# A change to a kernel

A Trainium2 kernel in raw Bass. Each change is traced through the code before it is run; then its result is given, and at the end why.

## The inputs

From the reference program:

~~~python
D_MODEL = 1024
BATCH = 1
SEQ = 512
DEPTH = 2
GRID_W = 64
CTX_LEN = 256
SSD_HEADS = 16
SSD_HEAD_DIM = 64
SSD_INNER = SSD_HEADS * SSD_HEAD_DIM
SSD_GROUPS = 2
SSD_STATE = 128
SSD_CONV = 5
SSD_CHUNK = 128
SSD_XBC = SSD_INNER + 2 * SSD_GROUPS * SSD_STATE
HG_HEADS = 8
HG_DK = 128
HG_DV = D_MODEL // HG_HEADS
HG_INNER_K = HG_HEADS * HG_DK
HG_INNER_V = HG_HEADS * HG_DV
HG_CHUNK = 64
IN_SIZES = (SSD_INNER, SSD_XBC, 2 * SSD_HEADS, HG_INNER_K, 2 * HG_INNER_K, HG_INNER_V, HG_INNER_V)
IN_TOTAL = sum(IN_SIZES)
MIX_OUT = SSD_INNER + HG_INNER_V
CONF_KERNEL = 31
D_FF = 2816
FFN_CONV = 3
N_EVEN = (DEPTH + 1) // 2
N_ODD = DEPTH // 2
ALPHA = (2 * DEPTH) ** 0.25
BETA = (8 * DEPTH) ** -0.25
EPS = 1e-5
F32 = jnp.float32
_first_inputs = first_inputs
_narrow_inputs = first_inputs
DEPTH_2 = 1
HEAD_DIM = 64
NSA_HEADS = 6
NSA_KV_HEADS = 2
NSA_GROUP = NSA_HEADS // NSA_KV_HEADS
RWKV_HEADS = 4
MOBA_HEADS = 6
D_NSA = NSA_HEADS * HEAD_DIM
CMP_LEN = 32
BIG = 1e9
def setup_inputs(seed=0):
    out = dict(first_inputs(seed))
    for name, value in second_inputs(seed + 1).items():
        if name != "x":
            out[name + "_2"] = value
    return out
def setup_inputs(seed=0):
    import zlib
    import numpy as np
    out = dict(_drawn_inputs(seed))
    spreads = {}
    factors = {'ssd_d': 8.0, 'nsa_cmp_pos_2': 2.858}
    for name, (base, spread) in spreads.items():
        noise = np.random.default_rng([zlib.crc32(name.encode()), seed]).standard_normal(out[name].shape)
        drawn = base * np.exp(spread * noise) if base else spread * noise
        out[name] = jnp.asarray(drawn.astype(out[name].dtype))
    for name, factor in factors.items():
        out[name] = (out[name] * factor).astype(out[name].dtype)
    return out
~~~

## The kernel

This version passes the check below. Parts that the changes do not touch are left out, as marked.

~~~python
from contextlib import ExitStack, contextmanager
import numpy as np
import concourse.bass as bass
from concourse import mybir
F32 = mybir.dt.float32
F32R = mybir.dt.float32r
U32 = mybir.dt.uint32
ALU = mybir.AluOpType
ACT = mybir.ActivationFunctionType
AX_X = mybir.AxisListType.X
P = 128
D = 1024
DT = D // P
SEQ = 512
# ... lines 15 to 19 left out
D_FF = 2816
# ... lines 21 to 23 left out
SSD_HEADS = 16
# ... lines 25 to 29 left out
SSD_K = 5
HG_HEADS = 8
MIX_AT = {}
at = 0
for part, size in (("z", SSD_IN), ("xbc", SSD_XBC), ("dt", 2 * SSD_HEADS), ("q", D), ("f", 2 * D), ("v", D), ("g", D)):
    MIX_AT[part] = at
    at += size
CONF_K = 31
CHUNK = 128
# ... lines 39 to 41 left out
NORM_EPS = 1e-6
# ... lines 43 to 47 left out
TT = SEQ // P
AT2 = {}
at = 0
for part, size in (("q", 384), ("kc", 128), ("vc", 128), ("ks", 128), ("vs", 128), ("kw", 128), ("vw", 128), ("gt", 18),
                   ("rw", 896), ("mq", 384), ("mk", 384), ("mv", 384)):
# ... lines 53 to 56 left out
ALWAYS = len(CONST)
# ... lines 58 to 72 left out
COL_AT = {}
at = 0
for name, (rows, length) in COLS.items():
# ... lines 76 to 104 left out
    for name, (rows, length) in COLS.items():
# ... lines 106 to 109 left out
LINE = 256
class Core:
    def __init__(self, nc, ctx):
        self.nc = nc
        self.stages = self.rooms = 0
        self.banks = [ctx.enter_context(nc.psum_tensor(f"bank{i}", [P, SEQ], F32)) for i in range(8)]
        self.const_sb = ctx.enter_context(nc.sbuf_tensor("const_sb", [P, ALWAYS, P], F32, align_bytes=LINE))
        self.some = {}
        self.cols_sb = ctx.enter_context(nc.sbuf_tensor("cols_sb", [P, N_COLS], F32))
        ctx.enter_context(nc.sbuf_tensor("arena", [P, ARENA // 4], F32, side="right", align_bytes=LINE))
# ... lines 120 to 131 left out
    def const(self, name):
        return self.const_sb[:, CONST_AT[name], :] if CONST_AT[name] < ALWAYS else self.some[name]
# ... lines 134 to 146 left out
    def col(self, name, tile, row=0):
# ... lines 148 to 150 left out
    def room(self, side=None, **shapes):
        self.rooms += 1
        n = self.rooms
        with ExitStack() as ctx:
            yield [ctx.enter_context(self.nc.sbuf_tensor(f"{name}_{n}", shape, F32, side=side, align_bytes=LINE)) for name, shape in shapes.items()]
# ... lines 156 to 169 left out
    def some_parts(self, **shapes):
        self.rooms += 1
        n = self.rooms
        with ExitStack() as ctx:
            yield [ctx.enter_context(self.nc.sbuf_tensor(f"{name}_{n}", shape, F32R, align_bytes=LINE)) for name, shape in shapes.items()]
    @contextmanager
    def stage(self, *names):
        self.stages += 1
        with self.nc.cleanup_on_exit():
            sems = [self.nc.alloc_semaphore(f"{n}_{self.stages}") for n in names]
# ... lines 180 to 189 left out
def three_passes(pe, bank, weights, acts, start, stop):
    pe.matmul(bank, weights[0], acts[0], start=start, stop=False)
    pe.matmul(bank, weights[0], acts[1], start=False, stop=False)
    return pe.matmul(bank, weights[1], acts[0], start=False, stop=stop)
def fill(pe, core, bank, count):
    for _ in range(count):
        pe.matmul(bank[:, :], core.const("ident"), core.const_sb[:, 0:TT, :].rearrange("p n q -> p (n q)"), start=True, stop=True)
def split_half(dve, slab, high, low, half, count, high_done, low_done):
    kt = slab.shape[1]
# ... lines 199 to 202 left out
def gemm(core, name, weights, acts, spans, out, tiles, unroll, bias=None, func=ACT.Identity, more=None,
         at=None, extra=(), dve_behind=None, act_behind=None, scale=lambda u: 1.0, also=()):
    kt = weights.shape[0] // P
# ... lines 206 to 212 left out
    at = at or (lambda tile: tile * P)
    with core.room(**{f"{name}_ring": [P, rings, kt, P]}) as (ring,), \
# ... lines 215 to 218 left out
        halves = [slice(0, kt // 2), slice(kt // 2, kt)]
        def bank(u, n):
            return core.banks[u * len(spans) + n][:, 0:spans[n][1]]
        def taken(k, n):
            start, size = spans[n]
            if isinstance(acts, list):
                source, at, start = acts[n], k, 0
            else:
                source, at = (more, k - DT) if more and k >= DT else (acts, k)
# ... lines 228 to 302 left out
def gemm_tokens(core, name, weights, acts, tiles, out, slabs, beside=None):
    w = weights if len(weights.shape) == 3 else weights.rearrange("(k p) f -> p k f", p=P)
    kt = w.shape[1]
# ... lines 306 to 308 left out
    def tokens(part, k, t):
        source, t = (sources[0], t) if t < TT else (sources[1], t - TT)
# ... lines 311 to 358 left out
class LayerFeed:
    def __init__(self, core, x, parts, form, scale, bias, func=ACT.Identity, stats=None):
        self.rstd, self.mean = stats or (core.banks[6][:, :], core.banks[7][:, :])
        self.x, self.parts, self.form, self.scale, self.bias, self.func = x, parts, form, scale, bias, func
    names = ["scaled", "centered", "formed", "fed_high", "fed"]
    take_at = {3: 0, 5: 1, 7: 2}
    def dve(self, dve, scaled, centered, formed, fed_high, fed, take_low=None):
        x, form = self.x, self.form
        def center(k):
# ... lines 368 to 389 left out
    def act(self, act, scaled, centered, formed, fed_high, fed, take_high=None):
        for k in range(DT):
# ... lines 392 to 394 left out
            act.activation(self.form[:, k % 2, :], self.x[:, k, :], self.func, scale=self.scale(k), bias=self.bias(k))\
               .then_inc(formed, 1)
            act.activation(self.parts[0][:, k, :], self.x[:, k, :], self.func, scale=self.scale(k), bias=self.bias(k))\
# ... lines 398 to 400 left out
class RootFeed:
    def __init__(self, core, x, parts, form, gain, rstd=None):
        self.rstd = core.banks[6][:, :] if rstd is None else rstd
        self.x, self.parts, self.form, self.gain = x, parts, form, gain
    names = ["formed", "fed_high", "fed"]
    def dve(self, dve, formed, fed_high, fed):
        def low(k):
            dve.wait_ge(fed_high, k + 1)
            dve.tensor_tensor(self.parts[1][:, k, :], self.form[:, k % 2, :], self.parts[0][:, k, :].bitcast(F32), ALU.subtract)\
# ... lines 410 to 422 left out
class PlainFeed:
# ... lines 424 to 426 left out
    def dve(self, dve, fed_high, fed):
        for k in range(DT):
            dve.wait_ge(fed_high, k + 1)
            dve.tensor_tensor(self.parts[1][:, k, :], self.x[:, k, :], self.parts[0][:, k, :].bitcast(F32), ALU.subtract).then_inc(fed, 1)
# ... lines 431 to 433 left out
def closing(core, name, weights, acts, x, gate=None, center=True, eps=EPS, ahead=0, nxt=None, source=None, feed=None, rest=None, sq=None, lead=None,
            slots=3):
    kt = weights.shape[0] // P
    w = weights.rearrange("(k p) f -> p k f", p=P)
    per = kt if kt <= 8 else kt // 2
    bounds, units, pieces, piece_of = [], [], [], {}
    for t in range(DT):
        first = min(max(ahead - t * kt, 0), kt)
        if first:
            bounds.append((t, 0, first, True))
        bounds += [(t, k0, min(k0 + per, kt), False) for k0 in range(first, kt, per)]
    if lead:
        bounds[1], bounds[2] = bounds[2], bounds[1]
    for t, k0, k1, prepared in bounds:
        if prepared:
            units.append((t, k0, k1, None))
        else:
            piece_of[len(pieces)] = len(units)
            units.append((t, k0, k1, len(pieces)))
            pieces.append((t, k0, k1))
    ends = {t: max(u for u, unit in enumerate(units) if unit[0] == t) for t in range(DT)}
    early = [u for u, unit in enumerate(units) if unit[3] is None]
# ... lines 456 to 462 stand in the diff
    names += lead.names if lead else []
    rows = {f"{name}_ring": [P, 2, per, P], f"{name}_shift": [P, SEQ], f"{name}_stat": [P, 7, TT], f"{name}_eps": [P, 1]}
    if sq is None:
        rows[f"{name}_sq"] = [P, 2, SEQ]
    with core.room(**rows) as (ring, shift, stat, eps_col, *own), \
# ... lines 468 to 475 stand in the diff
        feed_sems = extra[:len(feed.names)] if feed else []
        rest_sems = extra[len(feed_sems):] if rest else []
# ... lines 478 to 484 stand in the diff
                t, k0, k1 = pieces[n]
                if n >= 2 + ready:
                    sp.wait_ge(piece_low, n - 1 - ready)
                sp.dma_start(ring[:, n % 2, 0:k1 - k0], w[:, k0:k1, t * P:(t + 1) * P]).then_inc(piece_in[n % 2], 16)
            fetch(ready)
            fetch(ready + 1)
            if source is not None and not lead:
                sp.dma_start(x[:], source).then_inc(x_in, 16)
            for n in range(ready + 2, len(pieces)):
                fetch(n)
                if n == ready + 3 and lead:
                    sp.wait_ge(lead.fed_in(lead_sems), DT)
                    sp.dma_start(x[:], source).then_inc(x_in, 16)
                if n == ready + 3 and nxt is not None:
                    for slot in range(2):
                        sp.dma_start(core.pre_ring[:, slot], nxt[slot]).then_inc(next_in, 16)
        if lead:
            @block.gpsimd
            def _(pool):
                lead.pool(pool, lead_sems)
                pool.wait_ge(x_in, 16)
                for k in range(DT):
                    pool.tensor_scalar(x[:, k, :], x[:, k, :], ALPHA, None, ALU.mult).then_inc(x_ready, 1)
        @block.tensor
        def _(pe):
            def tile_bank(t):
                return core.banks[t % 4][:, :]
            def part(u, k):
                t, k0, k1, n = units[u]
                if n is None:
                    at = t * kt + k
                    return core.pre_high[:, at // DT, at % DT, :], core.pre_low[:, at // DT, at % DT, :]
                return high[n % slots][:, k - k0, :], low[n % slots][:, k - k0, :]
            def product(u, k):
                t = units[u][0]
# ... lines 520 to 547 stand in the diff
                for k in range(kt):
                    pe.wait_ge(feed_sems[-1], k + 1)
                    for u in range(2):
                        product(u, k)
                start = 2
            if lead:
                fill(pe, core, total, 2)
                for k in range(2 * DT):
                    lead.pe_beside(pe, k, lead_sems)
                    pe.wait_ge(lead.fed_in(lead_sems), k + 1)
                    for u in range(2):
                        if k == DT:
                            pe.wait_ge(piece_low, u + 1)
                        product(u + 2 * (k // DT), k)
                start = 4
            for t in range(DT):
                if t >= 4:
                    if center and t < 6:
                        pe.wait_ge(taken, t - 3)
                    else:
                        pe.wait_ge(r_done, t - 3)
# ... lines 569 to 595 stand in the diff
                t, k0, k1 = pieces[n]
                act.wait_ge(piece_in[n % 2], 16 * ((n - ready) // 2 + 1))
                if n >= slots:
                    act.wait_ge(used, piece_of[n - slots] + 1)
                act.activation(high[n % slots][:, 0:k1 - k0], ring[:, n % 2, 0:k1 - k0], ACT.Copy).then_inc(piece_high, 1)
            def square(k):
                act.wait_ge(r_done, k + 1)
                if k >= 2:
                    act.wait_ge(squares_up, max(k - 2, 1))
                act.activation(sq[:, k % 2, :], x[:, k, :], ACT.Square).then_inc(squared, 1)
            if feed and center:
# ... lines 607 to 613 left out
            elif not (feed and center):
                for n in range(slots):
                    take_high(n)
            if source is not None and not lead:
                act.wait_ge(x_in, 16)
                for k in range(DT):
                    act.activation(x[:, k, :], x[:, k, :], ACT.Identity, scale=ALPHA).then_inc(x_ready, 1)
            for u, (t, _, _, n) in enumerate(units):
                if n is not None and taken_first <= n + slots < len(pieces):
                    take_high(n + slots)
                if u == ends[t]:
                    if center and t == 1:
                        square(0)
                        square(1)
                    elif t < DT - 1 and not (center and t == 0):
                        square(t)
                    if t == 4 and nxt is not None:
                        act.wait_ge(next_in, 32)
                        if early:
                            act.wait_ge(used, early[-1] + 1)
                        for slot in range(2):
# ... lines 635 to 643 stand in the diff
                t, k0, k1 = pieces[n]
                dve.wait_ge(piece_high, n + 1 - ready)
                dve.tensor_tensor(low[n % slots][:, 0:k1 - k0], ring[:, n % 2, 0:k1 - k0],
                                  high[n % slots][:, 0:k1 - k0].bitcast(F32), ALU.subtract).then_inc(piece_low, 1)
            def subtract(k):
                if k < 2:
                    dve.wait_ge(taken, k + 1)
                dve.wait_ge(shift_done, 1)
                if source is not None:
                    dve.wait_ge(x_ready, k + 1)
                dve.tensor_tensor(x[:, k, :], x[:, k, :], shift[:, :], ALU.subtract).then_inc(r_done if k < 2 else shifted, 1)
            def take_residual(t):
                dve.wait_ge(used, ends[t] + 1)
                if source is not None:
                    dve.wait_ge(x_ready, t + 1)
                if center and t >= 2:
                    dve.wait_ge(shifted, t - 1)
                done = taken if center and t < 2 else r_done
                bank = core.banks[t % 4][:, :]
                if gate is None:
                    dve.tensor_tensor(x[:, t, :], bank, x[:, t, :], ALU.add).then_inc(done, 1)
# ... lines 665 to 670 stand in the diff
                first = k == 1
                if center:
                    dve.wait_ge(r_done, k + 1)
                    if not first:
                        dve.wait_ge(summed_up, k - 1)
                    dve.tensor_tensor(body[:, :], x[:, 0, :] if first else body[:, :], x[:, k, :], ALU.add).then_inc(summed_up, 1)
                dve.wait_ge(squared, k + 1)
                if not first:
                    dve.wait_ge(squares_up, k - 1)
                dve.tensor_tensor(body_sq[:, :], sq[:, 0, :] if first else body_sq[:, :], sq[:, k % 2, :], ALU.add)\
                   .then_inc(squares_up, 1)
            dve.memset(eps_col[:, :], eps).then_inc(eps_in, 1)
            if feed and center:
# ... lines 684 to 687 left out
                rest.dve(dve, take_low, *rest_sems)
            elif lead:
                lead.dve(dve, take_low, lead_sems)
            elif not (feed and center):
# ... lines 692 to 698 stand in the diff
                if u == ends[t]:
                    if center and t == 1:
                        dve.wait_ge(first_sum, 1)
                        dve.tensor_scalar(shift[:, :], total[:, :], 1.0 / P, None, ALU.mult).then_inc(shift_done, 1)
                        for k in range(3):
                            subtract(k)
                    elif center and 2 <= t < DT - 1:
                        subtract(t + 1)
                    if t < DT - 1:
                        add_up(t)
                    if t == 4 and nxt is not None:
                        for slot in range(2):
# ... lines 711 to 742 stand in the diff
        self.core, self.h, self.pad, self.acc, self.val, self.lit = core, h, pad, acc, val, lit
        self.taps, self.late, self.conv_w, self.conv_b, self.func = taps, late, conv_w, conv_b, func
    def pe_before(self, pe, t, value_in, tapped0, tapped1, active, products, high, low):
        if t == 3:
# ... lines 747 to 750 left out
    def act(self, act, take_high, value_in, tapped0, tapped1, active, products, high, low):
        act.activation(self.val[:, 1, :], self.core.banks[3][:, :], ACT.Identity).then_inc(value_in, 1)
        take_high(0)
        for j in range(2):
            if len(self.late[0] + self.late[1]):
                act.wait_ge((tapped0, tapped1)[j], len(self.late[0] + self.late[1]))
            act.activation(self.lit[:, j, :], self.acc[:, j, :], self.func, bias=self.conv_b(FT - 2 + j)).then_inc(active, 1)
# ... lines 758 to 762 left out
    def dve(self, dve, take_low, value_in, tapped0, tapped1, active, products, high, low):
        tapped = [tapped0, tapped1]
        done = 0
        for g, group in enumerate(self.late):
# ... lines 767 to 783 left out
        for j in range(2):
            dve.wait_ge(high, j + 1)
            dve.tensor_tensor(self.h[1][:, FT - 2 + j, :], self.lit[:, j, :], self.h[0][:, FT - 2 + j, :].bitcast(F32),
                              ALU.subtract).then_inc(low, 1)
# ... lines 788 to 794 left out
def glu_ffn(core, name, w_up, gate_at, value_at, w_down, make_feed, x, renew, width, interior, taps, middle, conv_w, conv_b, func,
# ... lines 796 to 802 left out
    with core.split_room(**{f"{name}_h": [P, FT, SEQ]}) as (h,), \
            core.room(**{f"{name}_pad": [P, 2, width], f"{name}_acc": [P, 2, SEQ], f"{name}_val": [P, 2, SEQ],
                         f"{name}_lit": [P, 2, SEQ]}) as (pad, acc, val, lit):
        with core.split_room(**{f"{name}_x": [P, DT, SEQ], f"{name}_w": [P, 2, DT, P]}) as (parts, (high, low)):
            feed = make_feed(parts, lit)
            names = ["slab_in0", "slab_in1", "high_done", "low_done", "tile_done", "banks_free", "bordered", "padded", "tapped0",
                     "tapped1", "active", "products", "h_high", "h_low", "slots_refilled", "next_in", "next_high"]
# ... lines 810 to 979 left out
def conformer_gate(core, w1, w2, x, renew, make_feed, conv):
    half = CONF_K // 2
# ... lines 982 to 996 left out
    with core.split_room(conf_x=[P, DT, SEQ], conf_w=[P, 2, DT, P]) as (parts, (high, low)), \
# ... lines 998 to 1000 left out
        with core.stage(*names, *feed.names) as (block, *sems):
# ... lines 1002 to 1007 left out
            total, squares = core.banks[6], core.banks[7]
# ... lines 1009 to 1076 left out
            def _(act):
# ... lines 1078 to 1082 left out
                def make_diag(j):
                    if j >= 2:
                        act.wait_ge(pe_tapped, j - 1)
                    for i, n in enumerate(theirs(j)):
                        done = act.activation(diag[:, j % 2, i, :], core.const("ident"), ACT.Copy,
                                              scale=core.col("conf_dw_w", j, n))
                    done.then_inc(diag_done, 1)
                def square(k):
                    act.wait_ge(r_done, k + 1)
                    if k >= 2:
                        act.wait_ge(summed, k - 1)
                    act.activation(sq[:, k % 2, :], conv[:, k, :], ACT.Square).then_inc(squared, 1)
# ... lines 1095 to 1100 left out
                for j in range(DT):
# ... lines 1102 to 1110 left out
                    act.activation(conv[:, j, :], pad[:, j % pads, half:half + SEQ], ACT.Identity,
                                   scale=core.col("conf_dw_w", j, half), bias=core.col("conf_dw_b", j)).then_inc(begun, 1)
# ... lines 1113 to 1133 left out
            def _(dve):
                count = [0]
# ... lines 1136 to 1148 left out
                def subtract(k):
# ... lines 1150 to 1204 left out
def second_entry(core, x, gain, bias):
    with core.room(se_sq=[P, 2, SEQ]) as (sq,):
        with core.stage("scaled", "centered", "formed_x", "squared", "summed", "var_done", "root_done") as (
# ... lines 1208 to 1223 left out
            def square(act, k):
                act.wait_ge(formed_x, k + 1)
                if k >= 2:
                    act.wait_ge(summed, k - 1)
                act.activation(sq[:, k % 2, :], x[:, k, :], ACT.Square).then_inc(squared, 1)
# ... lines 1229 to 1259 left out
def spread(ap, axis, count):
# ... lines 1261 to 1273 left out
class Modulation:
    def __init__(self, core, ada_w, mods, sources):
        self.core, self.mods, self.sources = core, mods, sources
# ... lines 1277 to 1281 left out
        s, part = n // 2, n % 2
        at = s % ADA_SLABS * ADA_W
        return self.w[s // ADA_SLABS][:, part * DT // 2:(part + 1) * DT // 2, at:at + ADA_W]
    def sums(self, pe, bank, slot, part, row, start, stop):
# ... lines 1286 to 1297 left out
    def bias(self, dve, bank, first, count):
# ... lines 1299 to 1312 left out
class Folds:
    names = ["scaled", "folded"]
    def __init__(self, core, mods):
        self.core, self.mods = core, mods
        self.gated_bias = core.in_arena("gated_bias", [P, DT], F32, ARENA - DT * 4)
    def pool(self, pool, scaled, folded):
        core, mods = self.core, self.mods
        for n, (layer, part) in enumerate(((0, 3), (1, 0), (1, 3))):
            shift, scale = [mods[layer][:, (part + e) * DT:(part + e + 1) * DT, 0] for e in range(2)]
            gain, bias = [core.cols_sb[:, COL_AT[name] + n:COL_AT[name] + 4 * DT:4] for name in ("post_ln_g", "post_ln_b")]
# ... lines 1323 to 1328 left out
        at = COL_AT["conf_b2"]
# ... lines 1330 to 1334 left out
def entry(core, w_in, w_dt, h, x, rows, xbc, dt_in, dt_w, ada):
    half = SSD_K // 2
# ... lines 1337 to 1345 left out
    with core.room(ctx_in=[P, DT, CTX], xbc_pad=[P, pads, LAT_PAD + CTX_PAD], xbc_ring=[P, 2, DT, P], ada_rows=[P, ADA_W],
# ... lines 1347 to 1351 left out
        piece_in, slab_in, x_in = [piece_in0, piece_in1, piece_in2], [slab_in0, slab_in1], [x_in0, x_in1]
        mods, ring, banks = ada.mods, ada.ring, core.banks
        sums_bank, turned_bank = banks[6], banks[7]
        def item(n):
            k, who = n % DT, n // DT
            src, size = ((x, SEQ), (ctx, CTX))[who]
            scale, shift = [mods[0][:, part * DT + k, who:who + 1] for part in (1, 0)]
# ... lines 1359 to 1444 left out
        def _(act):
# ... lines 1446 to 1472 left out
            for n in range(items):
                src, shape, parts, scale, shift = item(n)
# ... lines 1475 to 1510 left out
        def _(dve):
# ... lines 1512 to 1540 left out
            for n in range(items + 1):
                if n < items and n % 2 == 1:
                    src, shape, parts, scale, shift = item(n)
# ... lines 1544 to 1561 left out
def ssd_prepare(core, h, dt_w, rows, xbc, x_tok, b_tok, dt, a, left, faded, grown):
    tiles, heads, banks = TOK // P, 2 * SSD_HEADS, core.banks
# ... lines 1564 to 1567 left out
    with core.room(dt_rows=[heads, TOK], a_exp=[P, heads], soft=[P, tiles, heads]) as (by_head, a_exp, soft), \
# ... lines 1569 to 1572 left out
        sums = banks[1]
        here = lambda n: sums[:, n:n + heads * tiles].rearrange("p (d t h) -> p d t h", d=2, t=tiles)
        total = sums[:, heads * tiles:2 * heads * tiles].rearrange("p (t d h) -> p d t h", t=tiles, d=2)
        @block.tensor
        def _(pe):
# ... lines 1578 to 1599 left out
            half = tiles * SSD_HEADS
# ... lines 1601 to 1651 left out
def ssd_scan(core, ada, xbc, x_tok, b_tok, dt, a, share, faded, grown, y):
    banks = core.banks
# ... lines 1654 to 1661 left out
    with core.room(ssd_e=[P, 2, 4, P], ssd_fore=[P, 2, 4, P], ssd_back=[P, 2, 4, P],
# ... lines 1663 to 1668 left out
        piece_in, input_done, made, state_faded, taken = (
            [piece_in0, piece_in1], [input0, input1], [made0, made1], [faded0, faded1], [taken0, taken1])
# ... lines 1671 to 1693 left out
        def _(pool):
# ... lines 1695 to 1701 left out
            def scale(p):
# ... lines 1703 to 1725 left out
        def _(pe):
# ... lines 1727 to 1760 left out
            for i, (d, c) in enumerate(STEPS):
# ... lines 1762 to 1765 left out
                target = (off_bank, y_bank)[d]
# ... lines 1767 to 1909 left out
    with core.room(xbc=[P, XBC_T, TOK], dt_in=[P, DT, 2 * SSD_HEADS]) as (xbc, dt_in), \
# ... lines 1911 to 1918 left out
HALF_HEADS = HG_HEADS // 2
FLAT = HALF_HEADS * CHUNK
SMALL = 32
# ... lines 1922 to 1928 left out
    units = [(d, tile, g) for d, tile in ((1, lat + 1), (0, lat), (1, lat), (0, lat + 1), (1, lat - 1), (1, lat - 2), (1, lat - 3))
             for g in range(2)]
    last = len(units) - 1
# ... lines 1932 to 1935 left out
    banks = [core.banks[n] for n in (0, 2, 3, 4, 6, 7)]
    gates_here = GatesInStates()
    gate = core.in_arena("gate_first", [P, 2, SEQ], F32, 24 * 1024)
# ... lines 1939 to 1946 left out
        gates_here.use(stream, gate, sems=gate_sems, **gates_here.ends)
        decay, key, run, kt, fade = (f0, f1), (k0, k1), (r0, r1), (kt0, kt1), (fade0, fade1)
# ... lines 1949 to 2057 left out
        self.core, self.x, self.y, self.gates, self.mix = core, x, y, gates, mix
# ... lines 2059 to 2063 left out
        self.banks = [core.banks[1], core.banks[5]]
    @contextmanager
    def room(self):
        part = [P, self.per_half, P]
        with self.core.room(gate_ring=[P, 2, *part[1:]]) as (self.ring,), \
# ... lines 2069 to 2073 left out
        self.stream, self.core, self.gate = stream, stream.core, gate
        self.halves, self.first_half, self.first_unit = range(*prepared), prepared[0], multiplied[0]
        self.first_used, self.evicted, self.gated = multiplied[0] // stream.per_half, evicted[0], gated[0]
        slab_in0, slab_in1, self.high_done, self.low_done, self.used, self.gate_done, self.y_gated = sems
# ... lines 2078 to 2116 left out
        target = self.gate[:, s % 2, :] if s < DT else stream.gates[:, s - DT, :]
# ... lines 2118 to 2123 left out
    ends = dict(prepared=(0, 9), multiplied=(0, 28), evicted=(0, 2), gated=(0, 2))
# ... lines 2125 to 2147 left out
    ends = dict(prepared=(9, 32), multiplied=(28, 128), evicted=(2, 16), gated=(2, 8))
# ... lines 2149 to 2159 left out
        self.o_bank, self.counts, self.o_taken, self.o = o_bank, o_bank[1], o_taken, o
# ... lines 2161 to 2165 left out
        last = len(order) - 1
# ... lines 2167 to 2180 left out
        for e, at in self.square_at.items():
# ... lines 2182 to 2212 left out
        for h, at in self.high_at.items():
            if at == i:
                self.take_high(act, h)
        for s, at in self.evict_at.items():
            if at == i:
                self.evict(act, s)
        for e, at in self.square_at.items():
# ... lines 2220 to 2244 left out
        for h, at in self.low_at.items():
# ... lines 2246 to 2285 left out
    both = [core.in_arena(f"gkk{g}", [P, HALF_HEADS, CHUNK], F32, 6 * size + g * size // 2) for g in range(2)]
# ... lines 2287 to 2292 left out
        kt = weave
# ... lines 2294 to 2297 left out
        gates.use(stream, gate, sems=gate_sems[:len(GatePart.names)], **gates.ends)
# ... lines 2299 to 2533 left out
    with core.room(v=[P, lat, D]) as (v,), ExitStack() as kept:
# ... lines 2535 to 2551 left out
        with core.room(hg_first=state, **{f"hg_second{c}": state for c in range(lat)}) as (first, *second), stream.room(), \
# ... lines 2553 to 2562 left out
        self.core, self.y, self.o, self.gates, self.form, self.o_sq = core, y, o, gates, form, o_sq
        self.parts = (y_parts, o_parts)
        self.ready = [[part[:, n] for part in mix] for n in range(2)]
# ... lines 2566 to 2570 left out
    def counts(self):
        return self.core.banks[3]
# ... lines 2573 to 2578 left out
        _, inverted, o_squared, o_counted, _, o_spread, _, formed, _, _ = sems
# ... lines 2580 to 2598 left out
        root_done, _, o_squared, _, var_done, _, _, formed, fed_high, _ = sems
# ... lines 2600 to 2614 left out
        root_done, inverted, _, o_counted, var_done, o_spread, o_gated, formed, fed_high, fed = sems
        core = self.core
# ... lines 2617 to 2649 left out
    with core.room(o_hg=wide, br_var=[P, (SSD_G + DT) * TT]) as (o, var):
        with h.until_here() as parts:
            gates, mix, gates_at = gla(core, w_in, w_out, parts, h_ctx, o, const, ada, y, var)
        with core.some_parts(y_high=wide) as (y_high,), core.kept_room(gates_at, o_gates_place=wide, mix_place=wide), \
# ... lines 2654 to 2671 left out
        self.core, self.out, self.parts = core, out, parts
        self.state, self.x, self.sa, self.sq = state, x, sa, sq
        self.o = mix[:, 3:5, :]
        bank = core.banks[7]
# ... lines 2676 to 2685 left out
        c, part = q // 3, q % 3
# ... lines 2687 to 2701 left out
        c, part = q // 3, q % 3
# ... lines 2703 to 2735 left out
        c, part = q // 3, q % 3
# ... lines 2737 to 2759 left out
        core, o = self.core, self.o
# ... lines 2761 to 2768 left out
    banks = core.banks
    pairs = [(n, branch) for n, (_, _, _, branches) in enumerate(tiles) for branch in branches]
    ends = {p: n for p, (n, _) in enumerate(pairs) if p + 1 == len(pairs) or pairs[p + 1][0] != n}
    units = [(p, t, e) for p in range(len(pairs)) for t in QUERY_ORDER for e in range(2)]
# ... lines 2773 to 2776 left out
    with core.room(att_sq=[P, 2, SEQ], att_p=[P, depth, SEQ], att_pt=[P, 2, 2, TT, SEQ], att_top=[P, n_u], att_sum=[P, n_u],
                   att_root=[P, 2 * TT * (n_t + 2)]) as (sq, prob, prob_t, top, total, root), \
# ... lines 2779 to 2842 left out
            def count(n_tile):
                pe.wait_ge(squared, n_tile + 1)
                for t in range(TT):
                    at = 2 * (TT * n_tile + t)
                    mm = pe.matmul(banks[7][:, at:at + 2], sq[:, n_tile % 2, t * P:(t + 1) * P], core.const("head_ones")[:, ::HD],
                                   start=True, stop=True)
                mm.then_inc(counted, 1)
# ... lines 2850 to 2901 left out
            def square(n_tile):
                act.wait_ge(lifted, n_tile + 1)
                if n_tile >= 2:
                    act.wait_ge(counted, n_tile - 1)
                act.activation(sq[:, n_tile % 2, :], mix[:, tiles[n_tile][0], :], ACT.Square).then_inc(squared, 1)
# ... lines 2907 to 2944 left out
            dve.tensor_copy(ident[:, :], core.const("ident")).then_inc(masks_in, 1)
# ... lines 2946 to 2995 left out
SLOTS = 3
# ... lines 2997 to 3009 left out
        self.m, self.gate, self.bonus, self.b_out, self.a_in, self.fade = m, gate, bonus, b_out, a_in, fade
# ... lines 3011 to 3099 left out
            def part(s, k):
                if s < PREPARED:
                    return [core.pre_high[:, s, k, :], core.pre_low[:, s, k, :]]
                return [high[:, slot(s), k, :], low[:, slot(s), k, :]]
# ... lines 3104 to 3624 left out
def model(nc, x, ctx, const, cols, rows, lora, pos, ada_w, mix_w_dt, mix_w_in, mix_w_out, conf_w1, conf_w2, ffn_w_up, ffn_w_down,
          w_in_2, cmp_w1, cmp_w2, w_out_2, ffn_w_in_2, ffn_w_out_2, out):
    features = lambda a: a.rearrange("(k p) t -> p k t", p=P)
    with ExitStack() as stack:
        core = Core(nc, stack)
        mods = [stack.enter_context(nc.sbuf_tensor(f"mods{layer}", [P, 6 * DT, 2], F32)) for layer in range(DEPTH)]
# ... lines 3631 to 3715 left out
~~~

## The check

Each version is built for the chip and then run in the instruction-level simulator with its race detector on. The run must end, and the outputs must be finite and agree with the reference within bounds. A version can fail by a data race, a semaphore race, a deadlock, NaN or inf, wrong values, a read of memory that it has not written, or a refusal by the build. The simulator fills memory that was never written with NaN and refuses most reads of bytes that still belong to an earlier tile.

## Change 1, to the kernel above

~~~diff
--- before.py
+++ after.py
@@ -456,7 +456,7 @@
     ready = len(lead.ready) if lead else 0
     taken_first = ready + len(lead.take_at) if lead else slots
     names = ["piece_in0", "piece_in1", "piece_high", "piece_low", "used", "taken", "r_done", "squared", "first_sum", "shift_done",
-             "shifted", "body_sums", "last_sums", "counted", "var_done", "root_done", "inverted", "eps_in", "x_in",
+             "shifted", "half_used", "last_done", "last_squared", "body_counted", "squares_counted", "counted", "var_done", "root_done", "inverted", "eps_in", "x_in",
              "x_ready", "next_in", "next_high", "summed_up", "squares_up"]
     names += feed.names if feed else []
     names += rest.names if rest else []
@@ -468,8 +468,8 @@
             core.split_room(**{f"{name}_w": [P, slots - ready, per, P]}) as (own_w,), core.stage(*names) as (block, *sems):
         high, low = [[w_ready[n] for w_ready in (lead.ready if lead else ())] + [own_w[n][:, i] for i in range(slots - ready)]
                      for n in range(2)]
-        (piece_in0, piece_in1, piece_high, piece_low, used, taken, r_done, squared, first_sum, shift_done, shifted, body_sums,
-         last_sums, counted, var_done, root_done, inverted, eps_in, x_in, x_ready, next_in, next_high, summed_up,
+        (piece_in0, piece_in1, piece_high, piece_low, used, taken, r_done, squared, first_sum, shift_done, shifted, half_used,
+         last_done, last_squared, body_counted, squares_counted, counted, var_done, root_done, inverted, eps_in, x_in, x_ready, next_in, next_high, summed_up,
          squares_up, *extra) = sems
         piece_in = [piece_in0, piece_in1]
         sq = own[0] if own else sq
@@ -478,7 +478,10 @@
         lead_sems = extra[len(feed_sems):] if lead else []
         total, sums = core.banks[4], core.banks[5]
         body, body_sq = core.mean, core.rstd
-        kinds = (0, 1) if center else (1,)
+        last = DT - 1
+        last_banks = [core.banks[last % 4], core.banks[(last - 1) % 4]]
+        halves = [slice(0, SEQ // 2), slice(SEQ // 2, SEQ)]
+        blocks = [slice(0, TT // 2), slice(TT // 2, TT)]
         @block.sync
         def _(sp):
             def fetch(n):
@@ -520,28 +523,30 @@
                 mm = three_passes(pe, tile_bank(t), part(u, k), acts(k), k == 0, k == kt - 1)
                 if k == units[u][2] - 1:
                     mm.then_inc(used, 1)
-            def count(bank, source, column):
-                for b in range(TT):
-                    mm = pe.matmul(bank[:, column + b:column + b + 1], source[:, b * P:(b + 1) * P], core.const("ones")[:, 0:1],
+            def product_half(u, k, half):
+                cols = halves[half]
+                return three_passes(pe, last_banks[half][:, cols], part(u, k), [p[:, cols] for p in acts(k)], k == 0, k == kt - 1)
+            def count(bank, source, half):
+                for b in range(TT)[blocks[half]]:
+                    mm = pe.matmul(bank[:, b:b + 1], source[:, b * P:(b + 1) * P], core.const("ones")[:, 0:1],
                                    start=True, stop=True)
                 return mm
-            def count_body():
+            def count_half(half):
                 if center:
-                    pe.wait_ge(summed_up, DT - 2)
-                    count(sums, body, 0)
-                pe.wait_ge(squares_up, DT - 2)
-                count(sums, body_sq, TT).then_inc(body_sums, 1)
-            def count_last():
+                    pe.wait_ge(summed_up, DT - 1 + half)
+                    count(total, body, half).then_inc(body_counted, 1)
+                pe.wait_ge(squares_up, DT - 1 + half)
+                count(sums, body_sq, half).then_inc(squares_counted, 1)
+            def spread_tokens(row, target, half):
+                for b in range(TT)[blocks[half]]:
+                    pe.matmul(target[:, b * P:(b + 1) * P], stat[:, row, b:b + 1].broadcast_to([P, P]), core.const("ident"),
+                              start=True, stop=True)
+            def spread_half(half):
+                pe.wait_ge(inverted, (2 if center else 1) * half + 1)
+                spread_tokens(4, core.banks[6], half)
                 if center:
-                    pe.wait_ge(r_done, DT)
-                    count(total, x[:, DT - 1, :], 0)
-                pe.wait_ge(squared, DT)
-                count(total, sq[:, (DT - 1) % 2, :], TT).then_inc(last_sums, 1)
-            def spread_tokens(row, target):
-                for b in range(TT):
-                    mm = pe.matmul(target[:, b * P:(b + 1) * P], stat[:, row, b:b + 1].broadcast_to([P, P]), core.const("ident"),
-                                   start=True, stop=True)
-                return mm
+                    pe.wait_ge(inverted, 2 * half + 2)
+                    spread_tokens(5, core.banks[7], half)
             start = 0
             if feed:
                 fill(pe, core, total, 2)
@@ -569,27 +574,36 @@
                 if rest:
                     rest.pe_before(pe, t, *rest_sems)
                 for u, (tile, k0, k1, n) in enumerate(units):
-                    if tile != t or u < start:
+                    if tile != t or tile == last or u < start:
                         continue
                     if n is not None:
                         pe.wait_ge(piece_low, n + 1 - ready)
                     for k in range(k0, k1):
                         if rest and t == 0:
                             rest.pe_ready(pe, k, *rest_sems)
-                        if t == DT - 1 and k == kt - 3:
-                            count_body()
                         product(u, k)
                 if center and t == (2 if feed else 1):
                     pe.wait_ge(taken, 1)
                     pe.matmul(total[:, :], core.const("ones"), x[:, 0, :], start=True, stop=True).then_inc(first_sum, 1)
-            fill(pe, core, core.banks[6], 1)
-            count_last()
-            fill(pe, core, core.banks[6], 1)
-            pe.wait_ge(inverted, 1)
-            spread_tokens(4, core.banks[6])
-            if center:
-                pe.wait_ge(inverted, 2)
-                spread_tokens(5, core.banks[7])
+            for half in range(2):
+                for u, (tile, k0, k1, n) in enumerate(units):
+                    if tile != last:
+                        continue
+                    if half == 0:
+                        pe.wait_ge(piece_low, n + 1 - ready)
+                    else:
+                        pe.wait_ge(r_done, last)
+                    for k in range(k0, k1):
+                        if half == 1 and k == 5:
+                            count_half(0)
+                        mm = product_half(u, k, half)
+                mm.then_inc(half_used, 1)
+            spread_half(0)
+            pe.matmul(last_banks[0][:, 0:2 * P], core.const("ident"), core.const_sb[:, 0:2, :].rearrange("p n q -> p (n q)"), start=True,
+                      stop=True)
+            count_half(1)
+            fill(pe, core, last_banks[0], 1)
+            spread_half(1)
         @block.scalar
         def _(act):
             def take_high(n):
@@ -635,9 +649,22 @@
                             act.activation(core.pre_high[:, slot], core.pre_ring[:, slot], ACT.Copy).then_inc(next_high, 1)
             act.wait_ge(eps_in, 1)
             act.activation(stat[:, 6, 0:1], eps_col[:, 0:1], ACT.Sqrt)
-            square(DT - 1)
-            act.wait_ge(var_done, 1)
-            act.activation(stat[:, 3, :], stat[:, 3, :], ACT.Sqrt, bias=eps_col[:, 0:1]).then_inc(root_done, 1)
+            def square_half(half):
+                act.wait_ge(last_done, half + 1)
+                act.wait_ge(squares_up, last - 2)
+                act.activation(sq[:, last % 2, halves[half]], x[:, last, halves[half]], ACT.Square).then_inc(last_squared, 1)
+            def root(half):
+                at = blocks[half]
+                if center:
+                    act.wait_ge(var_done, half + 1)
+                    spread = stat[:, 3, at]
+                else:
+                    act.wait_ge(squares_counted, half + 1)
+                    spread = sums[:, 0:TT][:, at]
+                act.activation(stat[:, 3, at], spread, ACT.Sqrt, bias=eps_col[:, 0:1], scale=1.0 / D).then_inc(root_done, 1)
+            for half in range(2):
+                square_half(half)
+                root(half)
         @block.vector
         def _(dve):
             def take_low(n):
@@ -665,6 +692,43 @@
                 else:
                     dve.scalar_tensor_tensor(out=x[:, t, :], in0=bank, scalar=gate(t), in1=x[:, t, :], op0=ALU.mult, op1=ALU.add)\
                        .then_inc(done, 1)
+            def take_last(half):
+                cols = halves[half]
+                dve.wait_ge(half_used, half + 1)
+                if source is not None:
+                    dve.wait_ge(x_ready, DT)
+                if center:
+                    dve.wait_ge(shifted, last - 1)
+                bank = last_banks[half][:, cols]
+                if gate is None:
+                    dve.tensor_tensor(x[:, last, cols], bank, x[:, last, cols], ALU.add).then_inc(last_done, 1)
+                else:
+                    dve.scalar_tensor_tensor(out=x[:, last, cols], in0=bank, scalar=gate(last), in1=x[:, last, cols], op0=ALU.mult,
+                                             op1=ALU.add).then_inc(last_done, 1)
+                if center:
+                    dve.wait_ge(last_done, half + 1)
+                    dve.wait_ge(summed_up, DT - 2)
+                    dve.tensor_tensor(body[:, cols], body[:, cols], x[:, last, cols], ALU.add).then_inc(summed_up, 1)
+                dve.wait_ge(last_squared, half + 1)
+                dve.wait_ge(squares_up, DT - 2)
+                dve.tensor_tensor(body_sq[:, cols], body_sq[:, cols], sq[:, last % 2, cols], ALU.add).then_inc(squares_up, 1)
+            def invert(half):
+                at = blocks[half]
+                if center:
+                    dve.wait_ge(body_counted, half + 1)
+                    dve.tensor_copy(stat[:, 0, at], total[:, 0:TT][:, at]).then_inc(counted, 1)
+                    dve.wait_ge(counted, 2 * half + 1)
+                    dve.scalar_tensor_tensor(out=stat[:, 2, at], in0=stat[:, 0, at], scalar=1.0 / D, in1=stat[:, 0, at],
+                                             op0=ALU.mult, op1=ALU.mult).then_inc(counted, 1)
+                    dve.wait_ge(counted, 2 * half + 2)
+                    dve.wait_ge(squares_counted, half + 1)
+                    dve.tensor_tensor(stat[:, 3, at], sums[:, 0:TT][:, at], stat[:, 2, at], ALU.subtract).then_inc(var_done, 1)
+                dve.wait_ge(root_done, half + 1)
+                dve.reciprocal(stat[:, 4, at], stat[:, 3, at]).then_inc(inverted, 1)
+                if center:
+                    dve.wait_ge(inverted, 2 * half + 1)
+                    dve.scalar_tensor_tensor(out=stat[:, 5, at], in0=stat[:, 0, at], scalar=-1.0 / D, in1=stat[:, 4, at], op0=ALU.mult,
+                                             op1=ALU.mult).then_inc(inverted, 1)
             def add_up(k):
                 if k == 0:
                     return
@@ -692,7 +756,7 @@
                 for n in range(slots):
                     take_low(n)
             for u, (t, _, _, n) in enumerate(units):
-                if u == ends[t]:
+                if u == ends[t] and t < last:
                     take_residual(t)
                 if n is not None and taken_first <= n + slots < len(pieces):
                     take_low(n + slots)
@@ -711,32 +775,9 @@
                             dve.wait_ge(next_high, slot + 1)
                             dve.tensor_tensor(core.pre_low[:, slot], core.pre_ring[:, slot],
                                               core.pre_high[:, slot].bitcast(F32), ALU.subtract)
-            def stats(row, rows=1):
-                return stat[:, row:row + rows, :]
-            def counts(bank):
-                return bank[:, kinds[0] * TT:2 * TT].rearrange("p (r b) -> p r b", b=TT)
-            dve.wait_ge(body_sums, 1)
-            dve.tensor_copy(stats(kinds[0], len(kinds)), counts(sums)).then_inc(counted, 1)
-            dve.wait_ge(counted, 1)
-            dve.wait_ge(last_sums, 1)
-            dve.tensor_tensor(stats(kinds[0], len(kinds)), stats(kinds[0], len(kinds)), counts(total), ALU.add)\
-               .then_inc(counted, 1)
-            dve.wait_ge(counted, 2)
-            if center:
-                dve.scalar_tensor_tensor(out=stats(2), in0=stats(0), scalar=1.0 / D, in1=stats(0), op0=ALU.mult, op1=ALU.mult)\
-                   .then_inc(counted, 1)
-                dve.wait_ge(counted, 3)
-                dve.tensor_tensor(stats(3), stats(1), stats(2), ALU.subtract).then_inc(counted, 1)
-                dve.wait_ge(counted, 4)
-                dve.tensor_scalar(stats(3), stats(3), 1.0 / D, None, ALU.mult).then_inc(var_done, 1)
-            else:
-                dve.tensor_scalar(stats(3), stats(1), 1.0 / D, None, ALU.mult).then_inc(var_done, 1)
-            dve.wait_ge(root_done, 1)
-            dve.reciprocal(stats(4), stats(3)).then_inc(inverted, 1)
-            if center:
-                dve.wait_ge(inverted, 1)
-                dve.scalar_tensor_tensor(out=stats(5), in0=stats(0), scalar=-1.0 / D, in1=stats(4), op0=ALU.mult, op1=ALU.mult)\
-                   .then_inc(inverted, 1)
+            for half in range(2):
+                take_last(half)
+                invert(half)
 class LastPair:
     names = ["value_in", "late_tapped0", "late_tapped1", "late_active", "late_products", "late_high", "late_low"]
     def __init__(self, core, h, pad, acc, val, lit, taps, late, conv_w, conv_b, func):
~~~

### Trace

1. The hunks in order.
 - Names and unpacking: `body_sums`, `last_sums` go; `half_used`, `last_done`, `last_squared`, `body_counted`, `squares_counted` come.
 - Setup: `kinds` goes; `last`=7, `last_banks` = banks 3 and 2, `halves` = columns 0:256 and 256:512, `blocks` = 0:2 and 2:4.
 - PE helpers: `product_half`, `count` with a half, `count_half` (banks 4, 5), `spread_half` (banks 6, 7).
 - PE loop: tile 7 leaves the tile loop, runs as two column halves, then spreads, counts and fillers into bank 3.
 - ACT: `square_half` and `root`, with scale 1/D folded into Sqrt.
 - DVE: `take_last` and `invert` defined; `take_residual` only for t < 7; the old statistics block goes.

2. Names. The string list and the tuple both read `shifted, half_used, last_done, last_squared, body_counted, squares_counted, counted, var_done`. The order agrees, so `*extra` still begins at the feed names. The net growth is three semaphores.

3. Removed waits: `body_sums` 1, `last_sums` 1, `r_done` 8, `squared` 8. `r_done` now ends at 7: with center, subtract(0) and subtract(1) give 2 and tiles 2..6 give 5 more; without center, tiles 0..6 give 7. `squared` ends at 7, from squares 0..6. The printed waits ask at most 7 of `r_done` (`pe.wait_ge(r_done, last)`, `square(6)`) and 7 of `squared` (`add_up(6)`). No printed wait is stranded.

4. `used` is no longer raised by tile 7. Does a slot refill wait for it? `take_high(n)` waits on `piece_of[n - slots] + 1`. For kt=22, per=11, there are 15 pieces beside the early unit; the last n is 14, and 11 belongs to tile 6. For kt=8, n=5 looks at piece 2. For kt=16, with slots=4, the last looks at piece 11. None is in tile 7. `take_residual` reads `ends[t]` for t ≤ 6 only.

5. Both halves of tile 7 read the same weights. Can a slot be replaced between them? Tile 7 owns the last one or two pieces (13 and 14 at kt=22, slots 1 and 2). No later piece exists, and both stay. Half 0 waits `piece_low` to n+1-ready; half 1 follows it on PE. At kt=22 DVE reaches take_low(14) at unit 12, before its take_residual(6), so PE's wait for the last piece and the later `r_done` 7 close no cycle.

6. Banks at entry. Half 0 writes bank 3. The t=7 trip of the loop still runs `pe.wait_ge(r_done, t - 3)` = 4, which with center is reached after subtracts 0, 1 and residuals 2, 3; tile 3 has been read. Half 1 writes bank 2, last used by tile 6, and waits `r_done` 7, which is take_residual(6)'s increment. DVE then reads bank 3 while PE writes bank 2, which are different banks, as the PSUM page of the Trainium skill requires for concurrent engines.

7. Accumulation. Half 0 starts at k=0 and stops at kt-1 in bank 3; half 1 does so in bank 2. At k=5 of half 1 single-column start=True matmuls go to banks 4 and 5. The skill's PSUM page says `first_mm` clears bits of its own bank only and leaves data, so bank 2's partial sum stands, and half 1's counts leave half 0's columns in banks 4 and 5 readable. k=5 occurs once in every kt here (8, 16, 22), so `count_half(0)` runs once.

8. Does `count_half(0)` see its operands? `summed_up` and `squares_up` stand at 6 after add_up(1..6). `take_last(0)` makes each 7, `take_last(1)` 8. PE waits `DT - 1 + half` = 7 and 8. For `take_last(0)`: `half_used` 1 comes from the final mm of half 0; `shifted` reaches 6 from subtracts 2..7, matching `last - 1`.

9. Cycle check for half 0: PE ends half 0; DVE adds columns, `last_done` 1; ACT squares, `last_squared` 1; DVE raises `squares_up` to 7; PE at k=5 counts; DVE or ACT reads; ACT root, `root_done` 1; DVE inverts. PE then finishes half 1 and waits for `inverted`. Each link waits backwards only. Half 1 repeats it after `half_used` 2, and PE's `count_half(1)` comes after `spread_half(0)`, whose `inverted` DVE gives before it begins `take_last(1)`. No cycle.

10. ACT overwriting `sq[:, 1]`: its former content is square(5), read by add_up(5), which raises `squares_up` to 5. The wait is `last - 2` = 5. The halves touch disjoint columns.

11. Self-dependencies on DVE. The body update waits `last_done` half+1 and `summed_up` 6, covering add_up(6). The square update waits `last_squared` and `squares_up` 6. In `invert`, `counted` goes 1, 2, then 3, 4; the waits are 1, 2, 3, 4. With center `inverted` goes 1..4, with waits 1 and 3 on DVE and 1, 2, 3, 4 on PE; without it, 1 and 2 against half+1. All match.

12. Could PE write banks 4 or 5 while they are read? With center, PE moves to bank 5 while DVE copies bank 4. For half 1 PE waits `summed_up` 8, raised after `invert(0)`, whose copy was waited by `counted` and whose read of `sums` was passed through `var_done` and `root_done`. Without center ACT reads `sums` in `root(0)`; DVE waits `root_done` 1 before `take_last(1)`, so `squares_up` 8 implies that the read ended.

13. The fillers into bank 3: the first follows the wait for `inverted`, the second `count_half(1)`. DVE's read of bank 3 raised `last_done` 1, which ACT's square and so `squares_up`, `root_done` and `inverted` follow. DVE's later PSUM reads are of bank 2, then banks 4 and 5. No conflict. Banks 6 and 7 have no printed reader at the tail, and their old filler in bank 6 is gone.

14. Values. `stat[2]` = S²/D; `stat[3]` = Σx² − S²/D; Sqrt of that times 1/D plus eps is the old formula. Row 5 is −S/D times the inverse. Without center ACT reads Σx² directly with the same scale. Rows 0, 2, 3, 4 are written for `at` before each read; row 1 is no longer read. ACT may read PSUM, and each DVE instruction has at most one PSUM tensor.

15. Shapes. `p[:, cols]` slices the operands that went whole into a [P, 512] bank, giving 256 columns against a 256-column output. The definition of `acts(k)` is not printed; its entries already served as two-dimensional moving operands. `range(TT)[blocks[half]]` gives 0,1 and 2,3, and these blocks cover exactly columns 0:256 and 256:512.

16. Weighing. No fault was met. The riskiest new access is half 1's write into bank 2 while tile 6 might be unread, closed by `pe.wait_ge(r_done, last)`; next is the second count into bank 5, closed by the `squares_up` wait at 8. The remaining doubt is in the unprinted `acts(k)` and `rest` lines. The forecast is a pass.

Verdict before the run: it passes the check (chance of passing: 88 in 100).

### Result

The version passed the check. It also gave the right result on a Trainium2 chip.

## Why change 1 passed

A near version failed with a data race:

~~~text
PsumBankConflict: PSUM bank conflict (core 0): DVE READ(bank3) and the earlier PE WRITE(bank3) both use PSUM bank 3, partitions 0-31, and nothing orders them: the earlier instruction is PE instruction #4727 and engine DVE is only synchronized with PE instructions through #4712.
Prior Instruction I-8497 :  PE Matmult out=[dt.float32@bank3_set+256:[[512, 128], [1, 256]]] in=[dt.float32r@y_high_28_set+2304:[[4096, 128], [1, 256]], dt.float32r@mix_out_w_low_33_set+512:[[2048, 128], [1, 128]]] start_tensor_calc=False stop_tensor_calc=False tile_size=(128, 128) tile_position=(0, 0) 
[cut]
~~~

From that version to this one (the hunks that bear on the fault; 5 others are left out):

~~~diff
--- before.py
+++ after.py
@@ -480,4 +480,5 @@
         body, body_sq = core.mean, core.rstd
         last = DT - 1
+        last_banks = [core.banks[last % 4], core.banks[(last - 1) % 4]]
         halves = [slice(0, SEQ // 2), slice(SEQ // 2, SEQ)]
         blocks = [slice(0, TT // 2), slice(TT // 2, TT)]
@@ -525,8 +526,8 @@
             def product_half(u, k, half):
                 cols = halves[half]
-                return three_passes(pe, tile_bank(last)[:, cols], part(u, k), [p[:, cols] for p in acts(k)], k == 0, k == kt - 1)
-            def count(source, row, half):
+                return three_passes(pe, last_banks[half][:, cols], part(u, k), [p[:, cols] for p in acts(k)], k == 0, k == kt - 1)
+            def count(bank, source, half):
                 for b in range(TT)[blocks[half]]:
-                    mm = pe.matmul(sums[:, row * TT + b:row * TT + b + 1], source[:, b * P:(b + 1) * P], core.const("ones")[:, 0:1],
+                    mm = pe.matmul(bank[:, b:b + 1], source[:, b * P:(b + 1) * P], core.const("ones")[:, 0:1],
                                    start=True, stop=True)
                 return mm
@@ -591,4 +592,6 @@
                     if half == 0:
                         pe.wait_ge(piece_low, n + 1 - ready)
+                    else:
+                        pe.wait_ge(r_done, last)
                     for k in range(k0, k1):
                         if half == 1 and k == 5:
@@ -697,5 +700,5 @@
                 if center:
                     dve.wait_ge(shifted, last - 1)
-                bank = core.banks[last % 4][:, cols]
+                bank = last_banks[half][:, cols]
                 if gate is None:
                     dve.tensor_tensor(x[:, last, cols], bank, x[:, last, cols], ALU.add).then_inc(last_done, 1)
~~~

Tile 7 is now computed in two column halves, so PE multiplies half 1 while DVE reads half 0. The columns are disjoint, but the PSUM page of the Trainium skill keys collisions on bank × quadrant. Column slices do not separate engines. `last_banks = [core.banks[last % 4], core.banks[(last - 1) % 4]]` sends half 0 to bank 3 and half 1 to bank 2. `take_last` reads through the same list.

Bank 2 held tile 6. `pe.wait_ge(r_done, last)` waits for 7, which only `take_residual(6)` supplies. Bank 3 is free for half 0 because the t=7 trip waits for `r_done` 4.

The near version wrote both halves through `tile_bank(last)[:, cols]` and read `core.banks[last % 4][:, cols]`. Its message names a DVE read of bank 3 and PE #4727, a matmul with output `bank3_set+256`, 256 columns wide: half 1. DVE was synchronized with PE only through #4712. The DVE instruction is likely the residual read of half 0 in `take_last(0)`, though the message gives only the bank.

Banks 4 and 5 are likewise separated: `body` counts go to `total`, square counts to `sums`, so the second count can run while DVE copies the first.

The trace in hindsight. The forecast was right. Step 6 decided it: bank 3 for half 0, bank 2 for half 1, and `r_done` 7 from `take_residual(6)`. Step 12 closed the parallel risk in banks 4 and 5, and step 13 the fillers into bank 3. Step 15 left the unprinted `acts(k)` open and step 16 also the `rest` lines; the passing run in the simulator and the right result on the chip settle both for these inputs. Step 7's list of kt values rests partly on callers that are left out.

To carry over. When a PSUM tile is split into column halves so that one engine reads while PE writes, check that the halves lie in different banks and that a wait covers the last reader of the borrowed bank.
